# A change to a kernel

A Trainium2 kernel in raw Bass. Each change is traced through the code before it is run; then its result is given, and at the end why.

## The inputs

From the reference program:

~~~python
D_MODEL = 1024
BATCH = 1
SEQ = 1024
DEPTH = 1
CHUNK = 64
D_MIX = D_MODEL
ATT_HEADS = 8
ATT_KV_HEADS = 2
ATT_GROUP = ATT_HEADS // ATT_KV_HEADS
ATT_HEAD_DIM = 64
WINDOW = 128
WINDOW_CHUNKS = WINDOW // CHUNK
ML_HEADS = 4
ML_QK_DIM = 64
ML_V_DIM = 128
ML_CONV = 4
ML_F_BIAS_LO = 3.0
ML_F_BIAS_HI = 6.0
FFN_DIM = 2816
FFN_CONV = 3
EPS = 1e-6
ATT_Q_W = ATT_HEADS * ATT_HEAD_DIM
ATT_KV_W = ATT_KV_HEADS * ATT_HEAD_DIM
ML_QK_W = ML_HEADS * ML_QK_DIM
ML_V_W = ML_HEADS * ML_V_DIM
SPLIT_WIDTHS = (ATT_Q_W, ATT_KV_W, ATT_KV_W, ML_QK_W, ML_QK_W, ML_V_W, ML_V_W, ML_HEADS, ML_HEADS)
IN_W = ATT_Q_W + 2 * ATT_KV_W + 2 * ML_QK_W + 2 * ML_V_W + 2 * ML_HEADS
F_GATE_OFF = IN_W - ML_HEADS
kernel_name = 'hymba_swa_sink_mlstm_convffn'
_drawn_inputs = setup_inputs
def setup_inputs(seed: int = 0) -> dict:
    key = jax.random.key(seed)
    ks = jax.random.split(key, 16)
    f32 = jnp.float32
    def nrm(k, shape, scale):
        return jax.random.normal(k, shape, f32) * scale
    b_in = nrm(ks[3], (DEPTH, IN_W), 0.02)
    b_in = b_in.at[:, F_GATE_OFF:].add(jnp.linspace(ML_F_BIAS_LO, ML_F_BIAS_HI, ML_HEADS, dtype=f32))
    return {
        'x': nrm(ks[0], (BATCH, SEQ, D_MODEL), 1.0),
        'norm1_g': 1.0 + nrm(ks[1], (DEPTH, D_MODEL), 0.02),
        'w_in': nrm(ks[2], (DEPTH, D_MODEL, IN_W), D_MODEL ** -0.5),
        'b_in': b_in,
        'w_qk_conv': nrm(ks[4], (DEPTH, ML_CONV, 2 * ML_QK_W), ML_CONV ** -0.5),
        'b_qk_conv': nrm(ks[5], (DEPTH, 2 * ML_QK_W), 0.02),
        'attn_sinks': nrm(ks[6], (DEPTH, ATT_HEADS), 0.5),
        'g_att_out': 1.0 + nrm(ks[7], (DEPTH, ATT_Q_W), 0.02),
        'g_ml_out': 1.0 + nrm(ks[8], (DEPTH, ML_V_W), 0.02),
        'w_out': nrm(ks[9], (DEPTH, D_MIX, D_MODEL), D_MIX ** -0.5),
        'norm2_g': 1.0 + nrm(ks[10], (DEPTH, D_MODEL), 0.02),
        'w_up': nrm(ks[11], (DEPTH, D_MODEL, 2 * FFN_DIM), D_MODEL ** -0.5),
        'w_ffn_conv': nrm(ks[12], (DEPTH, FFN_CONV, 2 * FFN_DIM), FFN_CONV ** -0.5),
        'b_ffn_conv': nrm(ks[13], (DEPTH, 2 * FFN_DIM), 0.02),
        'w_down': nrm(ks[14], (DEPTH, FFN_DIM, D_MODEL), FFN_DIM ** -0.5),
        'final_g': 1.0 + nrm(ks[15], (D_MODEL,), 0.02),
    }
def setup_inputs(seed=0):
    import zlib
    import numpy as np
    out = dict(_drawn_inputs(seed))
    spreads = {}
    factors = {'b_qk_conv': 4.654,
     'attn_sinks': 8.0,
     'g_att_out': 5.317,
     'g_ml_out': 5.47,
     'norm2_g': 5.164,
     'b_ffn_conv': 5.125,
     'final_g': 2.866}
    for name, (base, spread) in spreads.items():
        noise = np.random.default_rng([zlib.crc32(name.encode()), seed]).standard_normal(out[name].shape)
        drawn = base * np.exp(spread * noise) if base else spread * noise
        out[name] = __import__('jax').numpy.asarray(drawn.astype(out[name].dtype))
    for name, factor in factors.items():
        out[name] = (out[name] * factor).astype(out[name].dtype)
    return out
~~~

## The kernel

This version passes the check below. Parts that the changes do not touch are left out, as marked.

~~~python
from contextlib import ExitStack
import concourse.bass as bass
from concourse import mybir
ALU = mybir.AluOpType
ACT = mybir.ActivationFunctionType
AX_X = mybir.AxisListType.X
F32 = mybir.dt.float32
F32R = mybir.dt.float32r
P = 128
D = 1024
S = 1024
NK = D // P
NT = S // P
HALF = 512
CHUNK = 64
NC = S // CHUNK
EPS = 1e-6
ATT_HEADS = 8
KV_HEADS = 2
HD = 64
ML_HEADS = 4
ML_QK = 64
ML_V = 128
ATT_SCALE = HD ** -0.5
ML_SCALE = ML_QK ** -0.5
# ... lines 26 to 31 left out
AQ, AK, AV, MQ, MK, MV, MO = 0, 4, 5, 6, 8, 10, 14
# ... lines 33 to 66 left out
def hymba_kernel(nc, x, norm1_g, w_in, b_in, w_qk_conv, b_qk_conv, attn_sinks, g_att_out, g_ml_out,
# ... lines 68 to 76 left out
    with ExitStack() as ctx:
# ... lines 78 to 83 left out
        def at(slot, name, shape, dt=F32, extra=0):
            return nc.alloc_sbuf_tensor_at(name, [P, *shape], dt, offset=base + slot * SLOT + extra)
# ... lines 86 to 96 left out
        zq = at(16, "zq", [NC, 4, CHUNK])
        x_in = at(16, "x_in", [NT, D])
        x_hat = at(24, "x_hat", [NT, D])
        junk0 = at(32, "junk0", [D])
        row_a = at(30, "row_a", [S])
        row_b = at(31, "row_b", [S])
        row_c = at(32, "row_c", [S])
        row_d = at(33, "row_d", [S])
        h2_hi_a = at(20, "h2_hi_a", [6, S], F32R)
        h2_b = at(30, "h2_b", [4, S], F32R)
        h2_lo_a = at(43, "h2_lo_a", [6, S], F32R)
        raw = at(34, "raw", [2, D])
        w_hi = [at(36 + 2 * s, f"w_hi{s}", [D], F32R) for s in range(2)]
        w_lo = [at(37 + 2 * s, f"w_lo{s}", [D], F32R) for s in range(2)]
        mix_hi = [at(36 + 2 * s, f"mix_hi{s}", [NK, P], F32R) for s in range(2)]
        mix_lo = [at(37 + 2 * s, f"mix_lo{s}", [NK, P], F32R) for s in range(2)]
        ml_v = at(20, "ml_v", [2, ML_HEADS, ML_V + 1])
        ml_k = at(21, "ml_k", [2, ML_HEADS * ML_QK], extra=64)
        ml_p = at(39, "ml_p", [2, 2, 2, P])
        att_va = at(21, "att_va", [NT, P])
# ... lines 117 to 123 stand in the diff
        decay = at(43, "decay", [ML_HEADS, S])
        qk_acc = at(47, "qk_acc", [2, S])
        reset = at(47, "reset", [S])
        ml_t = at(47, "ml_t", [2, ML_HEADS, P])
        gate_w = at(40, "gate_w", [NK, 2 * ML_HEADS])
        pair_rows = at(41, "pair_rows", [2, P])
        state = at(48, "state", [2, 2, ML_V + 1])
        q_inter = at(49, "q_inter", [2, S])
        h2_f = at(49, "h2_f", [NK, P])
        final_gb = at(50, "final_gb", [D])
        vec_rows = at(49, "vec_rows", [3, P])
        ysq = at(34, "ysq", [D])
        y = [at(s, f"y{n}", [D]) for n, s in enumerate([20, 21, 22, 23, 24, 25, 30, 31])]
# ... lines 137 to 141 left out
        eps = sb("eps", [P, 1])
        one = sb("one", [P, 1])
        ssq = sb("ssq", [P, NT])
        root = sb("root", [P, NT])
# ... lines 146 to 160 left out
        sq_att = sb("sq_att", [P, NC])
        sq_ml = sb("sq_ml", [P, NT, ML_HEADS])
        r_att0 = sb("r_att0", [P, NC])
        r_ml0 = sb("r_ml0", [P, NT * ML_HEADS])
        r_att = sb("r_att", [P, NC])
        r_ml = sb("r_ml", [P, NT, ML_HEADS])
        ss2 = sb("ss2", [P, NT, 2])
        ms2 = sb("ms2", [P, NT])
        ss3 = sb("ss3", [P, NT, 2])
        ms3 = sb("ms3", [P, NT])
        def column(name, n, k=1):
            c = VEC_ROWS[name] + n
            return vec[:, c:c + k]
# ... lines 174 to 180 stand in the diff
            gates_turned gates_t_ready carry_ready decay_arg decay_exp decay_made
            qk_tap qk_made q_inter_made
            wo_hi_made wo_split
            att_scored att_topped att_exped att_summed att_scaled att_v_turned att_v_made
            att_p_turned att_p_made att_done att_kept att_squared dve_step
            ml_scored ml_k_turned ml_v_turned ml_o_turned ml_summed ml_stated
            ml_gate_made ml_v_made ml_k_made ml_p_made ml_state_made ml_den ml_inv ml_divided ml_kept ml_squared ml_ones
            att_folded norm_rooted norm_made
            mix_scaled mix_turned mix_hi_made mix_lo_made out_done x1_added x1_squared x1_mean x1_rooted
            x1_rstd x1_scaled h2_turned h2_f_made h2_hi_made h2_lo_made
            ffn_hi_made ffn_split up_done conv_first conv_tap conv_made silu_made prod_made
            act_hi_made act_split down_done down_added final_g_loaded
            x2_squared x2_mean x2_rooted x2_rstd y_scaled y_made y2_made y_stored""".split()
# ... lines 194 to 206 left out
        def final_scale(i, half):
            c = slice(half * HALF, (half + 1) * HALF)
            return nc.vector.scalar_tensor_tensor(
                out=y[i][:, c].rearrange("p (c t) -> p c t", c=4), in0=x1(i, half), scalar=rstd[:, i:i + 1],
                in1=final_gb[:, c].rearrange("p (c t) -> p c t", c=4), op0=ALU.mult, op1=ALU.mult)
        def keys(n):
            return (0, CHUNK) if n == 0 else ((n - 1) * CHUNK, 2 * CHUNK)
        def x1(i, half):
            if half == 0:
                return zq[:, 2 * i:2 * i + 2, :, :].rearrange("p n j d -> p (n j d)").rearrange("p (c t) -> p c t", c=4)
            return z[:, MV:MV + 4, i * P:(i + 1) * P]
# ... lines 218 to 222 left out
        def _(sp):
# ... lines 224 to 227 left out
            for b in range(1, ZT + 1):
# ... lines 229 to 232 left out
                if j < 4:
                    for kv in range(KV_HEADS):
                        c = (j + 4 * kv) * HD
                        sp.dma_start(dst[:, :, kv * HD:(kv + 1) * HD], w_in_d[:, :, c:c + HD])\
# ... lines 237 to 241 left out
            for k in range(NK):
# ... lines 243 to 246 left out
                if k < 4:
                    kv, a = k // 2, k % 2
                    for pp in range(2):
                        r = (kv * 4 + 2 * pp + a) * HD
                        sp.dma_start(raw[pp * HD:(pp + 1) * HD, (k + 1) % 2, :], w_out_d[r:r + HD, :])\
# ... lines 252 to 255 left out
            for i in range(NT):
                if i < 2:
                    sp.wait_ge(s["ml_squared"], NT)
# ... lines 259 to 266 left out
            def load_group(g, last):
# ... lines 268 to 274 left out
                if not last:
# ... lines 276 to 296 left out
        def _(pool):
            nc.gpsimd.memset(ident[:, :], 0.0).then_inc(s["mem_made"], 1)
            nc.gpsimd.memset(eps[:, :], EPS).then_inc(s["mem_made"], 1)
            nc.gpsimd.memset(one[:, :], 1.0).then_inc(s["mem_made"], 1)
            r = VEC_ROWS
            pool.dma_start(vec_rows[0:NK, 0, :], norm1_g[0, :].rearrange("(n p) -> n p", p=P))\
                .then_inc(s["gain_loaded"], 16)
            pool.dma_start(gate_w[:, :, :], w_in_d[:, :, GATES:GATES + 2 * ML_HEADS]).then_inc(s["gate_w_loaded"], 16)
            pool.wait_ge(s["mem_made"], 1)
            nc.gpsimd.affine_select(out=ident[:, :], in_=ident[:, :], compare_op=ALU.not_equal, fill=1.0,
                                    base=0, pattern=[[-1, P]], channel_multiplier=1).then_inc(s["const_made"], 1)
            nc.gpsimd.memset(raw[:, 0, :], 0.0).then_inc(s["gate_w_cleared"], 1)
            nc.gpsimd.memset(fold[:, :], 0.0).then_inc(s["mem_made"], 1)
            nc.gpsimd.memset(pair_rows[0:ML_HEADS, :, :], 1.0).then_inc(s["mem_made"], 1)
            nc.gpsimd.memset(reset[:, :], 1.0).then_inc(s["mem_made"], 1)
            nc.gpsimd.memset(m_prev[:, :], 0.0).then_inc(s["mem_made"], 1)
            for kv in range(KV_HEADS):
                pool.dma_start(vec_rows[r["b_in"]:r["b_in"] + 4, 0, kv * HD:(kv + 1) * HD],
                               b_in[0, kv * 4 * HD:(kv + 1) * 4 * HD].rearrange("(c d) -> c d", d=HD))\
                    .then_inc(s["vec_loaded"], 16)
            pool.dma_start(vec_rows[r["b_in"] + 4:r["b_in"] + ZT, 0, :], b_in[0, 4 * P:ZT * P].rearrange("(n p) -> n p", p=P))\
                .then_inc(s["vec_loaded"], 16)
            for name, src in (("g2", norm2_g), ("g_ml", g_ml_out), ("b_qk", b_qk_conv),
                              ("b_ffn", b_ffn_conv)):
                rows = src.shape[1] // P
                pool.dma_start(vec_rows[r[name]:r[name] + rows, 0, :], src[0, :].rearrange("(n p) -> n p", p=P))\
                    .then_inc(s["vec_loaded"], 16)
            ga = g_att_out[0, :].rearrange("(v u a d) -> v a u d", v=2, u=2, a=2)
            for kv in range(2):
                pool.dma_start(vec_rows[r["g_att"] + 2 * kv:r["g_att"] + 2 * kv + 2, 0, :]
                               .rearrange("a (u d) -> a u d", u=2), ga[kv]).then_inc(s["vec_loaded"], 16)
            pool.dma_start(vec_rows[r["w_qk"]:r["w_qk"] + 4 * ML_TAPS, 0, :],
                           w_qk_conv[0].rearrange("t (n p) -> (t n) p", p=P)).then_inc(s["vec_loaded"], 16)
            for t in range(FFN_TAPS):
                row = t % 2 * 2 * FT
                pool.dma_start(vec_rows[row:row + 2 * FT, 1 + t // 2, :],
                               w_ffn_conv[0, t, :].rearrange("(n p) -> n p", p=P)).then_inc(s["vec_loaded"], 16)
            for a, col in ((0, 0), (32, ML_HEADS)):
                pool.dma_start(gate_b[a:a + ML_HEADS, :], b_in[0, GATES + col:GATES + col + ML_HEADS]
                               .rearrange("(n a) -> n a", a=1)).then_inc(s["small_loaded"], 16)
            pool.dma_start(sinks[:, :], attn_sinks[0, :].partition_broadcast(P)).then_inc(s["small_loaded"], 16)
            pool.wait_ge(s["mem_made"], 7)
            nc.gpsimd.memset(reset[:, 0:S:P], 0.0).then_inc(s["const_made"], 1)
            for n, off in enumerate((0, 64, -64)):
                if n:
                    pool.wait_ge(s["const_made"], 2 + n)
                nc.gpsimd.affine_select(out=fold[:, :], in_=fold[:, :], compare_op=ALU.not_equal, fill=1.0,
                                        base=off, pattern=[[-1, P]], channel_multiplier=1)\
                    .then_inc(s["const_made"], 1)
            nc.gpsimd.affine_select(out=pair_rows[0:ML_HEADS, :, :].rearrange("h r (e d) -> h r e d", e=2),
# ... lines 347 to 349 left out
                .then_inc(s["const_made"], 1)
            pool.wait_ge(s["x_turned"], 16)
            nc.gpsimd.memset(row_a[0:36, :], 0.0).then_inc(s["const_made"], 1)
            nc.gpsimd.memset(row_c[0:ML_HEADS, :], 0.0).then_inc(s["const_made"], 1)
# ... lines 354 to 359 left out
                pool.dma_start(decay[:, h, :], negmax_d[h, :].partition_broadcast(P))\
                  .then_inc(s["rows_spread"], 16)
                pool.dma_start(q_inter[(h % 2) * 64:(h % 2) * 64 + 64, h // 2, :],
                             inter_d[h, :].partition_broadcast(64)).then_inc(s["rows_spread"], 16)
            for i in range(NT):
                pool.wait_ge(s["decay_exp"], i + 1)
                d = decay[:, :, i * P:(i + 1) * P]
                nc.gpsimd.affine_select(out=d, in_=d, compare_op=ALU.is_ge, fill=0.0, base=0,
                                        pattern=[[0, ML_HEADS], [1, P]], channel_multiplier=-1)\
                    .then_inc(s["decay_made"], 1)
            for n in range(NC):
                _, kw = keys(n)
                pool.wait_ge(s["att_summed"], 3 * n + 3)
# ... lines 373 to 378 stand in the diff
                nc.gpsimd.tensor_tensor(y[i][:, HALF:], y[i][:, HALF:], final_gb[:, HALF:], ALU.mult)\
                    .then_inc(s["y2_made"], 1)
# ... lines 381 to 391 stand in the diff
                half, k = n // NK, n % NK
                if n == 0:
                    act.wait_ge(s["gain_ready"], 1)
                act.wait_ge(s["x_turned"], n + 1)
                nc.scalar.activation(h_hi[:, k, half * HALF:(half + 1) * HALF], x_bank(n), ACT.Copy,
                                     scale=column("g1", k)).then_inc(s["h_hi_made"], 1)
            def weight_high(b):
                if b == 0:
                    act.wait_ge(s["gate_w_spread"], 2)
                else:
                    act.wait_ge(raw_loaded[b % 2], RAW_COUNT[b])
                if b >= 2:
                    act.wait_ge(s["z_done"], b - 1)
# ... lines 405 to 407 left out
            def z_keep(b):
                act.wait_ge(s["z_done"], b + 1)
                src = pz[b % 2]
                if b == 0:
                    act.wait_ge(s["const_made"], 8)
                    act.wait_ge(s["small_loaded"], 48)
# ... lines 414 to 426 left out
                act.wait_ge(s["vec_ready"], 1)
# ... lines 428 to 431 left out
                if j < AK:
                    nc.scalar.activation(zq[:, :, j, :], src[:, :].rearrange("p (n t) -> p n t", t=CHUNK),
# ... lines 434 to 452 left out
            def att_exps(n):
                _, kw = keys(n)
                act.wait_ge(s["att_topped"], 3 * n + 3)
                if n >= 2:
                    act.wait_ge(s["att_p_turned"], n - 1)
                for j in range(4):
                    sc = bank[4 + j // 2][:, (j % 2) * P:(j % 2) * P + kw]
                    nc.scalar.activation(probs[:, n % 2, j, 0:kw], sc, ACT.Exp,
                                         bias=neg_top[:, n % 2, j:j + 1], scale=ATT_SCALE,
                                         accum_out=total[:, n % 2, j:j + 1])
                nc.scalar.activation(sink_e[:, n % 2, :], sink_arg[:, n % 2, :], ACT.Exp).then_inc(s["att_exped"], 1)
            def att_v_keep():
                act.wait_ge(s["att_v_turned"], 1)
                for c, dst in enumerate((att_va[:, 0:4, :], att_va[:, 4:8, :], att_vb[:, 0:4, :], att_vb[:, 4:7, :])):
                    w = dst.shape[1]
                    last = nc.scalar.activation(dst, bank[4 + c][:, 0:w * P].rearrange("p (n d) -> p n d", n=w),
# ... lines 469 to 483 stand in the diff
                nc.scalar.activation(wo_hi[:, k, :], raw[:, (k + 1) % 2, :], ACT.Copy, scale=gain)\
                    .then_inc(s["wo_hi_made"], 1)
# ... lines 486 to 491 stand in the diff
                nc.scalar.activation(ml_v[:, i % 2, :, 0:ML_V], bank[5].rearrange("p (h d) -> p h d", h=ML_HEADS),
                                     ACT.Copy).then_inc(s["ml_v_made"], 1)
            for b in range(ZT + 1):
                if b + 2 <= ZT:
                    weight_high(b + 2)
                if b == ATT_BLOCK - 1:
                    att_v_keep()
                for half in range(2):
                    n = att_step(b + 1, half)
                    if half == 1 and b == ATT_BLOCK - 2:
                        decay_exps()
                    if 0 <= n < NC:
                        att_exps(n)
                    if half == 0:
# ... lines 506 to 511 stand in the diff
                        for m in range(2):
                            silu_qk(conv_step(n) // 8 * 2 + m)
            def ml_gate_keep(i):
                act.wait_ge(s["ml_o_turned"], i + 1)
                if i == 0:
                    act.wait_ge(s["att_done"], NC)
                if i >= 2:
                    act.wait_ge(s["ml_kept"], i - 1)
                nc.scalar.activation(ml_gate[:, i % 2, :, :], bank[6].rearrange("p (h t) -> p h t", h=ML_HEADS),
                                     ACT.Sigmoid).then_inc(s["ml_gate_made"], 1)
            def ml_square(i):
# ... lines 523 to 531 stand in the diff
                nc.scalar.activation(r_ml0[:, i0 * ML_HEADS:i1 * ML_HEADS],
                                     sq_ml[:, i0:i1, :].rearrange("p i h -> p (i h)"), ACT.Sqrt,
                                     bias=eps[:, :], scale=1.0 / ML_V).then_inc(s["norm_rooted"], 1)
            wo_high(0)
            for i in range(NT):
                if i:
                    ml_v_keep(i)
# ... lines 539 to 546 stand in the diff
            norm_roots(0, NORM_TILES)
            act.wait_ge(s["att_folded"], 1)
            nc.scalar.activation(r_att0[:, :], bank[4][:, 0:NC], ACT.Sqrt, bias=eps[:, :],
                                 scale=1.0 / (ATT_HEADS * HD)).then_inc(s["norm_rooted"], 1)
            def mix_high(i):
                act.wait_ge(s["mix_turned"], i + 1)
                if i >= 2:
                    act.wait_ge(s["out_done"], 2 * (i - 1))
                nc.scalar.activation(mix_hi[i % 2][:, :, :].rearrange("p k t -> p (k t)"), pz[1][:, :], ACT.Copy)\
                    .then_inc(s["mix_hi_made"], 1)
            def h2_high(i):
                act.wait_ge(s["h2_f_made"], i + 1)
                t = slice(i * P, (i + 1) * P)
                nc.scalar.activation(h2_hi_a[:, :, t], h2_f[:, 0:6, :], ACT.Copy)
                nc.scalar.activation(h2_b[:, 0:2, t], h2_f[:, 6:8, :], ACT.Copy).then_inc(s["h2_hi_made"], 1)
            def x1_square(i, half):
                act.wait_ge(s["x1_added"], 2 * i + half + 1)
                nc.scalar.activation(x_again[:, i % 2, half * HALF:(half + 1) * HALF]
                                     .rearrange("p (c t) -> p c t", c=4), x1(i, half), ACT.Square,
                                     accum_out=ss2[:, i, half:half + 1]).then_inc(s["x1_squared"], 1)
            def x1_root(i):
                act.wait_ge(s["x1_mean"], i + 1)
                nc.scalar.activation(root[:, i:i + 1], ms2[:, i:i + 1], ACT.Sqrt, bias=eps[:, :], scale=1.0 / D)\
# ... lines 570 to 577 left out
            act.wait_ge(s["ml_squared"], NT)
# ... lines 579 to 591 left out
            def group(g, first, last):
# ... lines 593 to 625 left out
                if not last:
# ... lines 627 to 629 left out
                if not last:
# ... lines 631 to 638 left out
            for i in range(NT):
                if i:
                    act.wait_ge(s["x2_squared"], i)
                for half in range(2):
                    act.wait_ge(s["down_added"], 16 * (GROUPS - 1) + 2 * i + half + 1)
                    last = nc.scalar.activation(ysq[:, half * HALF:(half + 1) * HALF]
                                                .rearrange("p (c t) -> p c t", c=4), x1(i, half), ACT.Square,
                                                accum_out=ss3[:, i, half:half + 1])
                last.then_inc(s["x2_squared"], 1)
                act.wait_ge(s["x2_mean"], i + 1)
                nc.scalar.activation(root[:, i:i + 1], ms3[:, i:i + 1], ACT.Sqrt, bias=eps[:, :], scale=1.0 / D)\
# ... lines 650 to 655 left out
        def _(dve):
# ... lines 657 to 661 left out
            dve.wait_ge(s["gain_turned"], 1)
            nc.vector.tensor_copy(vec[:, 0:NK], bank[7][:, 0:NK]).then_inc(s["gain_ready"], 1)
            def spread_gates():
                dve.wait_ge(s["gate_w_loaded"], 16)
# ... lines 666 to 670 left out
            def x_scale(i):
                dve.wait_ge(s["x_rooted"], i + 1)
                nc.vector.reciprocal(rstd[:, i:i + 1], root[:, i:i + 1]).then_inc(s["x_rstd"], 1)
                dve.wait_ge(s["x_rstd"], i + 1)
                nc.vector.tensor_scalar(x_hat[:, i, :], x_in[:, i, :], rstd[:, i:i + 1], None, ALU.mult)\
                    .then_inc(s["x_scaled"], 1)
            def h_low(n):
# ... lines 678 to 680 left out
                nc.vector.scalar_tensor_tensor(out=h_lo[:, k, t], in0=x_bank(n), scalar=column("g1", k),
                                               in1=h_hi[:, k, t].bitcast(F32), op0=ALU.mult, op1=ALU.subtract)\
# ... lines 683 to 691 left out
            dve.wait_ge(s["vec_turned"], 3)
            nc.vector.tensor_copy(vec[:, NK:VEC_A], bank[4][:, NK:VEC_A])
            nc.vector.tensor_copy(vec[:, VEC_A:VEC_A + VEC_B], bank[5][:, 0:VEC_B])
            nc.vector.tensor_copy(vec[:, VEC_A + VEC_B:VECS], bank[6][:, 0:VEC_C]).then_inc(s["vec_ready"], 1)
# ... lines 696 to 705 left out
            def gate_sums(a, b, c, b32, c32, d32):
# ... lines 707 to 709 left out
                row(nc.vector.tensor_tensor_scan(d32, reset[32:36, :], b32, 0.0, ALU.mult, ALU.add), ROW_CUM)
# ... lines 711 to 714 left out
            def gate_maxima(a, b, c, d):
# ... lines 716 to 722 left out
                row(nc.vector.tensor_scalar(d, d, -1.0, None, ALU.mult), ROW_NEGMAX)
            def conv_tap(m):
# ... lines 725 to 727 left out
                if back == 0:
# ... lines 729 to 731 left out
                    nc.vector.tensor_scalar(qk_acc[:, n % 2, :], z[:, j, :], w, column("b_qk", n), ALU.mult,
                                            ALU.add).then_inc(s["qk_tap"], 1)
                else:
                    dve.wait_ge(s["qk_tap"], m)
                    nc.vector.scalar_tensor_tensor(out=qk_acc[:, n % 2, back:], in0=z[:, j, 0:S - back], scalar=w,
                                                   in1=qk_acc[:, n % 2, back:], op0=ALU.mult, op1=ALU.add)\
                        .then_inc(s["qk_tap"], 1)
            def scale_q(n):
                dve.wait_ge(s["qk_made"], n + 1)
                dve.wait_ge(s["rows_spread"], 16 * 8)
                nc.vector.scalar_tensor_tensor(out=q_inter[:, n, :], in0=q_inter[:, n, :], scalar=ML_SCALE,
                                               in1=z[:, MQ + n, :], op0=ALU.mult, op1=ALU.mult)\
                    .then_inc(s["q_inter_made"], 1)
            def decay_args():
# ... lines 746 to 750 left out
                for n in range(2):
                    last = nc.vector.tensor_copy(gates_t[:, n, :, :], turned[:, :, 32 * n:32 * n + ML_HEADS])
                last.then_inc(s["gates_t_ready"], 1)
# ... lines 754 to 759 left out
                dve.wait_ge(s["small_loaded"], 48)
                for a in range(2):
                    rows = slice(a * 64, (a + 1) * 64)
                    nc.vector.tensor_copy(sink[rows, :], sinks[rows, a:ATT_HEADS:2])
                    last = nc.vector.tensor_scalar(neg_sink[rows, :], sinks[rows, a:ATT_HEADS:2], -1.0, None,
                                                   ALU.mult)
                after(last)
            def att_top(n):
                _, kw = keys(n)
                u = n % 2
                dve.wait_ge(s["att_scored"], n + 1)
                for kv in range(KV_HEADS):
                    sc = bank[4 + kv][:, 0:256].rearrange("p (g t) -> p g t", g=2)[:, :, 0:kw]
                    last = nc.vector.tensor_reduce(top[:, u, 2 * kv:2 * kv + 2], sc, AX_X, ALU.max)
                last.then_inc(s["att_topped"], 1)
                dve.wait_ge(s["att_topped"], 3 * n + 1)
                nc.vector.scalar_tensor_tensor(out=neg_top[:, u, :], in0=top[:, u, :], scalar=-ATT_SCALE,
                                               in1=neg_sink[:, :], op0=ALU.mult, op1=ALU.min)\
# ... lines 778 to 790 left out
            def att_p_keep(n):
                _, kw = keys(n)
                u = n % 2
                dve.wait_ge(s["att_p_turned"], n + 1)
# ... lines 795 to 798 left out
            def att_keep(n):
                dve.wait_ge(s["att_done"], n + 1)
                nc.vector.tensor_copy(zq[:, n, :, :],
                                      bank[7][:, 0:256].rearrange("p (j d) -> p j d", j=4))\
                    .then_inc(s["att_kept"], 1)
            def wo_low(k):
                dve.wait_ge(s["wo_hi_made"], k + 1)
                gain = column("g_att", k) if k < 4 else column("g_ml", k - 4)
                nc.vector.scalar_tensor_tensor(out=wo_lo[:, k, :], in0=raw[:, (k + 1) % 2, :], scalar=gain,
                                               in1=wo_hi[:, k, :].bitcast(F32), op0=ALU.mult, op1=ALU.subtract)\
                    .then_inc(s["wo_split"], 1)
            def ml_ones():
                dve.wait_ge(s["att_done"], NC)
                for b in range(2):
                    last = nc.vector.memset(ml_v[:, b, :, ML_V:ML_V + 1], 1.0)
                last.then_inc(s["ml_ones"], 1)
            def ml_weigh(i):
# ... lines 816 to 819 left out
                for e in range(2):
                    last = nc.vector.scalar_tensor_tensor(
                        out=ml_p[:, i % 2, e, :, :], in0=bank[2 + e][:, 0:256].rearrange("p (r t) -> p r t", r=2),
                        scalar=ML_SCALE, in1=decay[:, e:ML_HEADS:2, i * P:(i + 1) * P], op0=ALU.mult, op1=ALU.mult)
                last.then_inc(s["ml_p_made"], 1)
# ... lines 825 to 827 left out
                w = decay[:, :, (i + 1) * P - 1:(i + 1) * P].to_broadcast([P, ML_HEADS, ML_QK])
                nc.vector.tensor_tensor(ml_k[:, i % 2, :].rearrange("p (h d) -> p h d", h=ML_HEADS),
                                        bank[4][:, 0:256].rearrange("p (h d) -> p h d", h=ML_HEADS), w, ALU.mult)\
                    .then_inc(s["ml_k_made"], 1)
            for b in range(ZT + 1):
                for half in range(2):
                    n = att_step(b + 1, half)
                    if 0 <= n < NC:
# ... lines 836 to 838 left out
                    if 0 <= n - 2 < NC:
                        att_p_keep(n - 2)
                    if 0 <= n - 3 < NC:
# ... lines 842 to 846 left out
                    if 0 <= n < NC:
# ... lines 848 to 856 left out
            def ml_carry(i):
# ... lines 858 to 861 left out
                for r in range(2):
                    new = state[:, (i + 1) % 2, r, :]
                    add = bank[7][:, r * 256:r * 256 + ML_V + 1]
                    if i == 0:
                        nc.vector.tensor_copy(new, add).then_inc(s["ml_state_made"], 1)
                    else:
                        nc.vector.scalar_tensor_tensor(out=new, in0=state[:, i % 2, r, :],
                                                       scalar=carry[:, r, i:i + 1], in1=add, op0=ALU.mult,
                                                       op1=ALU.add).then_inc(s["ml_state_made"], 1)
            def ml_out(i):
                u = i % 2
                dve.wait_ge(s["ml_summed"], i + 1)
                num = pz[0][:, :].rearrange("p (e c) -> p e c", e=2)[:, :, 0:2 * (ML_V + 1)]\
                    .rearrange("p e (r c) -> p e r c", r=2)
                d4 = den[:, u, :].rearrange("p (e r) -> p e r", e=2)
                nc.vector.scalar_tensor_tensor(out=d4, in0=num[:, :, :, ML_V], scalar=-1.0,
                                               in1=gates_t[:, 1, i, :].rearrange("p (r e) -> p e r", r=2),
                                               op0=ALU.mult, op1=ALU.max).then_inc(s["ml_den"], 1)
                dve.wait_ge(s["ml_den"], 2 * i + 1)
                nc.vector.tensor_tensor(d4, num[:, :, :, ML_V], d4, ALU.max).then_inc(s["ml_den"], 1)
# ... lines 882 to 895 stand in the diff
            def mix_scale(i):
                dve.wait_ge(s["norm_made"], 2 if i < NORM_TILES else 3)
                for n in (2 * i, 2 * i + 1):
                    v = zq[:, n, :, :]
                    nc.vector.tensor_scalar(v, v, r_att[:, n:n + 1], None, ALU.mult)
                v = z[:, MV:MV + 4, i * P:(i + 1) * P]
                nc.vector.tensor_tensor(v, v, r_ml[:, i, :].unsqueeze(2).to_broadcast([P, ML_HEADS, P]), ALU.mult)\
                    .then_inc(s["mix_scaled"], 1)
            def mix_low(i):
                dve.wait_ge(s["mix_hi_made"], i + 1)
                nc.vector.tensor_tensor(mix_lo[i % 2][:, :, :].rearrange("p k t -> p (k t)"), pz[1][:, :],
                                        mix_hi[i % 2][:, :, :].rearrange("p k t -> p (k t)").bitcast(F32),
                                        ALU.subtract).then_inc(s["mix_lo_made"], 1)
# ... lines 909 to 916 left out
            def x1_scale(i):
# ... lines 918 to 921 left out
                nc.vector.reciprocal(rstd[:, i:i + 1], root[:, i:i + 1]).then_inc(s["x1_rstd"], 1)
# ... lines 923 to 925 left out
                for half in range(2):
                    last = nc.vector.tensor_scalar(x_hat2[:, half * HALF:(half + 1) * HALF]
                                                   .rearrange("p (c t) -> p c t", c=4), x1(i, half),
                                                   rstd[:, i:i + 1], None, ALU.mult)
                last.then_inc(s["x1_scaled"], 1)
            def h2_low(i):
# ... lines 932 to 934 left out
                for half in range(2):
                    k = slice(half * 4, half * 4 + 4)
                    last = nc.vector.tensor_tensor(h2_f[:, k, :], h2_bank(i, half).rearrange("p (k t) -> p k t", k=4),
                                                   column("g2", half * 4, 4).unsqueeze(2).to_broadcast([P, 4, P]),
                                                   ALU.mult)
                last.then_inc(s["h2_f_made"], 1)
# ... lines 941 to 943 left out
                nc.vector.tensor_tensor(h2_b[:, 2:4, t], h2_f[:, 6:8, :], h2_b[:, 0:2, t].bitcast(F32), ALU.subtract)\
                    .then_inc(s["h2_lo_made"], 1)
            def up_low(m):
                dve.wait_ge(s["ffn_hi_made"], m + 1)
                nc.vector.tensor_tensor(w_lo[m][:, :], raw[:, m, :], w_hi[m][:, :].bitcast(F32), ALU.subtract)\
                    .then_inc(s["ffn_split"], 1)
            ml_carry(0)
            wo_low(0)
            for i in range(NT):
                if i + 1 < NT:
                    ml_weigh(i + 1)
                if i == NT - 1:
                    dve.wait_ge(s["norm_rooted"], 2)
# ... lines 957 to 969 stand in the diff
                if i + 1 < NT:
                    mix_low(i + 1)
                if i + 2 < NT:
                    mix_scale(i + 2)
                add_x(i, 0)
                if i == NT - 1:
                    up_low(0)
                if i >= 1:
                    h2_low(i - 1)
                add_x(i, 1)
                x1_scale(i)
            up_low(1)
            h2_low(NT - 1)
            def group(g, first, last):
# ... lines 984 to 987 left out
                def taps(m):
# ... lines 989 to 992 left out
                    nc.vector.scalar_tensor_tensor(out=dst[:, 1:], in0=pz[up][:, 0:S - 1],
                                                   scalar=vec[:, bass.ds(c + (VEC_A + 2 * FT), 1)], in1=dst[:, 1:],
                                                   op0=ALU.mult, op1=ALU.add).then_inc(s["conv_tap"], 1)
                    dve.wait_ge(s["conv_tap"], 4 * g + m + 1)
                    nc.vector.scalar_tensor_tensor(out=dst[:, 2:], in0=pz[up][:, 0:S - 2],
                                                   scalar=vec[:, bass.ds(c + VEC_A, 1)], in1=dst[:, 2:],
                                                   op0=ALU.mult, op1=ALU.add).then_inc(s["conv_made"], 1)
                def product(pair):
                    dve.wait_ge(s["silu_made"], 2 * g + pair + 1)
                    dve.wait_ge(s["conv_made"], 4 * g + 2 * pair + 2)
                    nc.vector.tensor_tensor(conv_g[:, pair, :], conv_g[:, pair, :], conv_u[:, pair, :], ALU.mult)\
# ... lines 1004 to 1022 left out
                if not last:
                    low(6, w_lo[0][:, :], w_hi[0][:, :])
                taps(2)
                if not last:
# ... lines 1027 to 1044 left out
            def finish(i):
# ... lines 1046 to 1049 left out
                nc.vector.reciprocal(rstd[:, i:i + 1], root[:, i:i + 1]).then_inc(s["x2_rstd"], 1)
# ... lines 1051 to 1060 left out
        def _(pe):
            mm = nc.tensor.matmul
            pe.wait_ge(s["const_made"], 1)
            pe.wait_ge(s["gain_loaded"], 16)
            nc.tensor.transpose(bank[7][:, 0:NK], vec_rows[0:NK, 0, :], ident[0:NK, 0:NK]).then_inc(s["gain_turned"], 1)
            def turn_x(i, features):
                pe.wait_ge(s["x_scaled"], i + 1)
                for k in features:
                    if i == 0 and k == NK - 1:
                        pe.wait_ge(s["gain_ready"], 1)
# ... lines 1071 to 1078 left out
            def project(dst, hi, lo, xs, halves=(0, 1), beside=None, parts_made=None):
                for k in range(NK):
# ... lines 1081 to 1086 left out
                    for w, v, first, last in ((hi, xh, k == 0, False), (hi, xl, False, False),
                                              (lo, xh, False, k == NK - 1)):
                        for h in halves:
                            ins = mm(dst[:, h * HALF:(h + 1) * HALF], w[:, c], v[:, h * HALF:(h + 1) * HALF],
                                     start=first, stop=last)
# ... lines 1092 to 1109 left out
            pe.wait_ge(s["vec_loaded"], 16 * 13)
            for n, rows in enumerate((VEC_A, VEC_B, VEC_C)):
                nc.tensor.transpose(bank[4 + n][:, 0:rows], vec_rows[0:rows, n, :], ident[0:rows, 0:rows])\
                    .then_inc(s["vec_turned"], 1)
# ... lines 1114 to 1146 left out
            def score(n):
# ... lines 1148 to 1152 left out
                for u in range(2):
                    for kv in range(KV_HEADS):
                        rows = slice(kv * HD, (kv + 1) * HD)
                        ins = mm(bank[4 + kv][:, u * P:u * P + kw],
                                 zq[rows, n, 2 * u:2 * u + 2, :].rearrange("p c t -> p (c t)"),
                                 z[rows, AK, k0:k0 + kw], start=True, stop=True)
                ins.then_inc(s["att_scored"], 1)
            def turn_probs(n):
# ... lines 1161 to 1166 left out
                ins.then_inc(s["att_p_turned"], 1)
            def attend(n):
                _, kw = keys(n)
                pe.wait_ge(s["att_p_made"], n + 1)
                if n:
                    pe.wait_ge(s["att_kept"], n)
                v = att_vb[:, n // 2 - 1, :] if n and n % 2 == 0 else att_va[:, n // 2, :]
                for j in range(4):
                    kv = j // 2
                    ins = mm(bank[7][:, j * HD:(j + 1) * HD], probs_t[0:kw, n % 2, j, :],
                             v[0:kw, kv * HD:(kv + 1) * HD], start=True, stop=True)
                ins.then_inc(s["att_done"], 1)
            def attention(block):
                def beside(half):
# ... lines 1181 to 1183 left out
                    if 0 <= n < NC:
                        score(n)
                    if 0 <= n - 3 < NC:
                        attend(n - 3)
                    if 0 <= n - 2 < NC:
# ... lines 1189 to 1192 left out
            def ml_score(i):
# ... lines 1194 to 1211 left out
                for h in range(ML_HEADS):
                    ins = nc.tensor.transpose(bank[5][:, h * P:(h + 1) * P], z[:, MV + h, t], ident[:, :])
                ins.then_inc(s["ml_v_turned"], 1)
            def ml_turn_gate(i):
                if i:
                    pe.wait_ge(s["ml_gate_made"], i)
# ... lines 1218 to 1223 left out
            def ml_state(i):
# ... lines 1225 to 1228 left out
                else:
                    pe.wait_ge(s["att_kept"], NC)
                for h in range(ML_HEADS):
                    rows = slice((h % 2) * 64, (h % 2) * 64 + 64)
                    ins = mm(bank[7][rows, (h // 2) * 256:(h // 2) * 256 + ML_V + 1],
                             ml_k[:, i % 2, h * ML_QK:(h + 1) * ML_QK], ml_v[:, i % 2, h, :], start=True, stop=True)
                ins.then_inc(s["ml_stated"], 1)
            def ml_sum(i):
                pe.wait_ge(s["ml_p_made"], i + 1)
                pe.wait_ge(s["ml_v_made"], i + 1)
                if i:
                    pe.wait_ge(s["ml_divided"], 2 * i)
                    pe.wait_ge(s["ml_state_made"], 2 * i)
                    pe.wait_ge(s["q_inter_made"], 2)
                for h in range(ML_HEADS):
                    rows = slice((h % 2) * 64, (h % 2) * 64 + 64)
                    c = (h % 2) * HALF + (h // 2) * (ML_V + 1)
                    dst = pz[0][:, c:c + ML_V + 1]
                    ins = mm(dst, ml_p[:, i % 2, h % 2, h // 2, :], ml_v[:, i % 2, h, :], start=True, stop=i == 0)
# ... lines 1248 to 1251 left out
            def turn_mix(i):
                pe.wait_ge(s["mix_scaled"], i + 1)
                if i:
                    pe.wait_ge(s["mix_lo_made"], i)
                for n in (2 * i, 2 * i + 1):
                    for kv in range(2):
                        dst = pz[1][:, 2 * kv * P:(2 * kv + 2) * P].rearrange("p (a t) -> p a t", a=2)
                        c = (n % 2) * CHUNK
                        nc.tensor.transpose(dst[:, :, c:c + CHUNK],
                                            zq[:, n, 2 * kv:2 * kv + 2, :].rearrange("p j d -> p (j d)"), ident[:, :])
                for h in range(ML_HEADS):
                    ins = nc.tensor.transpose(pz[1][:, (4 + h) * P:(5 + h) * P], z[:, MV + h, i * P:(i + 1) * P],
                                              ident[:, :])
                ins.then_inc(s["mix_turned"], 1)
# ... lines 1266 to 1285 left out
                    pe.wait_ge(s["h2_f_made"], i)
                for k in range(NK):
                    ins = nc.tensor.transpose(h2_bank(i, k // 4)[:, k % 4 * P:(k % 4 + 1) * P],
                                              x_hat2[:, k * P:(k + 1) * P], ident[:, :])
                ins.then_inc(s["h2_turned"], 1)
            for b in range(ATT_BLOCK, ZT + 1):
                z_block(b, attention(b))
            ml_turn_gate(0)
            ml_state(0)
            for i in range(NT):
                if i + 1 < NT:
                    ml_score(i + 1)
                    ml_turn_gate(i + 1)
                if i == NT - 1:
# ... lines 1300 to 1309 stand in the diff
                def beside():
                    if i:
                        turn_h2(i - 1)
                out_project(i, beside)
            def up(g, m):
                q = (0, 1, 2, 3)[m]
                pe.wait_ge(s["ffn_split"], 6 * g + q + 1)
                pe.wait_ge(s["conv_made"], 4 * g + m - 1)
                u = m % 2
                project(pz[u], w_hi[u], w_lo[u], h2).then_inc(s["up_done"], 1)
            def down_parts(dst, k, n, first, last):
                i, c = n // 2, slice((n % 2) * HALF, (n % 2 + 1) * HALF)
                ah, al = (v[:, k, i * P:(i + 1) * P] for v in (act_hi, act_lo))
                mm(dst, ah, wd_hi[:, k, c], start=first, stop=False)
                mm(dst, ah, wd_lo[:, k, c], start=False, stop=False)
                return mm(dst, al, wd_hi[:, k, c], start=False, stop=last)
# ... lines 1326 to 1395 left out
~~~

## The check

Each version is built for the chip and then run in the instruction-level simulator with its race detector on. The run must end, and the outputs must be finite and agree with the reference within bounds. A version can fail by a data race, a semaphore race, a deadlock, NaN or inf, wrong values, a read of memory that it has not written, or a refusal by the build. The simulator fills memory that was never written with NaN and refuses most reads of bytes that still belong to an earlier tile. The race detector takes semaphore waits and drains, with what follows from them, as order. Queue order serves between TensorE's matmuls and transposes, except in the row-tile case below; on another engine it does not order a compute instruction's write after an earlier compute instruction's read, whatever the distance. It also counts as data races, when nothing orders them, two engines on one PSUM bank and 32-partition quadrant, reads included; two matmuls from different row tiles of one tiling mode into one bank and quadrant; and two Pool instructions in which different Q7 cores both read or both write the same 16 partitions, the cores being counted from each operand's start partition. A wait on an engine's compute instruction covers its earlier compute instructions. Most reads of SBUF or PSUM bytes last written under another tensor's name are refused, padding included.

## Change 1, to the kernel above

~~~diff
--- before.py
+++ after.py
@@ -117,7 +117,8 @@
         att_vb = at(42, "att_vb", [NT - 1, P])
         probs = at(40, "probs", [2, 4, P])
         probs_t = at(41, "probs_t", [2, 4, P])
-        junk2 = at(40, "junk2", [512])
+        ml_squares = at(40, "ml_squares", [ML_HEADS, P])
+        att_squares = at(20, "att_squares", [4, HD])
         ml_gate = at(42, "ml_gate", [2, ML_HEADS, P])
         x_again = at(40, "x_again", [2, D])
         x_hat2 = at(42, "x_hat2", [D])
@@ -174,7 +175,7 @@
         pz = [ctx.enter_context(nc.psum_tensor(f"pz{s}", [P, 2 * HALF], F32)) for s in range(2)]
         pd = [ctx.enter_context(nc.psum_tensor(f"pd{s}", [P, HALF], F32)) for s in range(4)]
         bank = [pz[0][:, 0:HALF], pz[0][:, HALF:], pz[1][:, 0:HALF], pz[1][:, HALF:]] + [p[:, :] for p in pd]
-        names = """vec_loaded gain_loaded gain_turned gain_ready small_loaded gate_w_loaded const_made mem_made vec_turned vec_ready
+        names = """table_loaded vec_loaded gain_loaded gain_turned gain_ready small_loaded gate_w_loaded const_made mem_made vec_turned vec_ready
             x_squared x_mean x_rooted x_rstd x_scaled x_turned h_hi_made h_lo_made
             gate_w_cleared gate_w_spread z_hi_made z_split z_done z_evac
             gi_ready gf_ready f_abs f_exp f_ln row_step inter_made floor_made rows_stored rows_spread
@@ -373,6 +374,11 @@
                 p = probs[:, n % 2, :, 0:kw]
                 nc.gpsimd.tensor_tensor(p, p, inv[:, n % 2, :].unsqueeze(2).to_broadcast([P, 4, kw]), ALU.mult)\
                     .then_inc(s["att_scaled"], 1)
+            for i in range(NT):
+                pool.wait_ge(s["ml_divided"], 2 * i + 2)
+                pool.wait_ge(s["ml_gate_made"], i + 1)
+                nc.gpsimd.tensor_tensor(z[:, MV:MV + 4, i * P:(i + 1) * P], ml_t[:, i % 2, :, :],
+                                        ml_gate[:, i % 2, :, :], ALU.mult).then_inc(s["ml_kept"], 1)
             pool.wait_ge(s["final_g_loaded"], 16)
             for i in range(NT - 1):
                 pool.wait_ge(s["y_scaled"], i + 1)
@@ -381,11 +387,14 @@
         @block.scalar
         def _(act):
             act.wait_ge(s["mem_made"], 3)
+            nc.scalar.activation(root[:, 0:1], eps[:, :], ACT.Sqrt).then_inc(s["table_loaded"], 1)
             def x_square(i):
                 act.wait_ge(x_loaded[i], 16)
                 nc.scalar.activation(junk0[:, :], x_in[:, i, :], ACT.Square, accum_out=ssq[:, i:i + 1])\
                     .then_inc(s["x_squared"], 1)
                 act.wait_ge(s["x_squared"], i + 1)
+                if i == 0:
+                    act.wait_ge(s["table_loaded"], 1)
                 nc.scalar.activation(root[:, i:i + 1], ssq[:, i:i + 1], ACT.Sqrt, bias=eps[:, :], scale=1.0 / D)\
                     .then_inc(s["x_rooted"], 1)
             def h_high(n):
@@ -469,15 +478,13 @@
                                                 ACT.Copy)
                 last.then_inc(s["att_v_made"], 1)
             def att_square(n):
+                act.wait_ge(s["att_kept"], n + 1)
                 if n == 0:
-                    act.wait_ge(s["att_kept"], NC)
-                    act.wait_ge(s["att_p_turned"], NC)
+                    act.wait_ge(s["att_scored"], 5)
                 else:
                     act.wait_ge(s["att_squared"], n)
-                if n >= 6:
-                    act.wait_ge(s["ml_squared"], n // 3 - 1)
-                nc.scalar.activation(junk2[:, n % 2 * 256:(n % 2 + 1) * 256].rearrange("p (j d) -> p j d", j=4),
-                                     zq[:, n, :, :], ACT.Square, accum_out=sq_att[:, n:n + 1]).then_inc(s["att_squared"], 1)
+                nc.scalar.activation(att_squares[:, :, :], zq[:, n, :, :], ACT.Square,
+                                     accum_out=sq_att[:, n:n + 1]).then_inc(s["att_squared"], 1)
             def wo_high(k):
                 act.wait_ge(wo_loaded[(k + 1) % 2], WO_COUNT[k])
                 gain = column("g_att", k) if k < 4 else column("g_ml", k - 4)
@@ -486,6 +493,8 @@
             def ml_v_keep(i):
                 act.wait_ge(s["ml_v_turned"], i + 1)
                 act.wait_ge(s["ml_ones"], 1)
+                if i == 0:
+                    act.wait_ge(s["att_squared"], NC)
                 if i >= 2:
                     act.wait_ge(s["ml_stated"], i - 1)
                     act.wait_ge(s["ml_summed"], i - 1)
@@ -506,6 +515,8 @@
                         z_keep(b)
                         if b == 3:
                             gate_exps()
+                    if 0 <= n - 5 < NC:
+                        att_square(n - 5)
                     if n == 20:
                         ml_v_keep(0)
                     if n >= 0 and conv_step(n) in (7, 15):
@@ -523,9 +534,8 @@
                 act.wait_ge(s["ml_kept"], i + 1)
                 if i:
                     act.wait_ge(s["ml_squared"], i)
-                act.wait_ge(s["att_squared"], min(3 * i + 6, NC))
                 for h in range(ML_HEADS):
-                    last = nc.scalar.activation(junk2[:, h * P:(h + 1) * P], z[:, MV + h, i * P:(i + 1) * P], ACT.Square,
+                    last = nc.scalar.activation(ml_squares[:, h, :], z[:, MV + h, i * P:(i + 1) * P], ACT.Square,
                                                 accum_out=sq_ml[:, i, h:h + 1])
                 last.then_inc(s["ml_squared"], 1)
             def norm_roots(i0, i1):
@@ -539,8 +549,6 @@
                 ml_gate_keep(i)
                 if i + 1 < NK:
                     wo_high(i + 1)
-                for n in range(3 * i, min(3 * i + 3, NC)):
-                    att_square(n)
                 if 0 <= i - 1 < NORM_TILES:
                     ml_square(i - 1)
             act.wait_ge(s["ml_squared"], NORM_TILES)
@@ -882,14 +890,12 @@
                 dve.wait_ge(s["ml_den"], 2 * i + 2)
                 nc.vector.reciprocal(inv_den[:, u, :], den[:, u, :]).then_inc(s["ml_inv"], 1)
                 dve.wait_ge(s["ml_inv"], i + 1)
+                if i >= 2:
+                    dve.wait_ge(s["ml_kept"], i - 1)
                 for e in range(2):
                     nc.vector.tensor_tensor(ml_t[:, u, e:ML_HEADS:2, :], num[:, e, :, 0:ML_V],
                                             inv_den[:, u, 2 * e:2 * e + 2].unsqueeze(2).to_broadcast([P, 2, ML_V]),
                                             ALU.mult).then_inc(s["ml_divided"], 1)
-                dve.wait_ge(s["ml_divided"], 2 * i + 2)
-                dve.wait_ge(s["ml_gate_made"], i + 1)
-                nc.vector.tensor_tensor(z[:, MV:MV + 4, i * P:(i + 1) * P], ml_t[:, u, :, :],
-                                        ml_gate[:, u, :, :], ALU.mult).then_inc(s["ml_kept"], 1)
             def norms(i0, i1):
                 nc.vector.reciprocal(r_ml[:, i0:i1, :].rearrange("p i h -> p (i h)"),
                                      r_ml0[:, i0 * ML_HEADS:i1 * ML_HEADS]).then_inc(s["norm_made"], 1)
@@ -957,13 +963,13 @@
                     nc.vector.reciprocal(r_att[:, :], r_att0[:, :]).then_inc(s["norm_made"], 1)
                     norms(0, NORM_TILES)
                     mix_scale(0)
+                    mix_scale(1)
+                    mix_low(0)
                 ml_out(i)
                 if i + 1 < NK:
                     wo_low(i + 1)
                 if i + 2 < NT:
                     ml_carry(i + 1)
-            mix_low(0)
-            mix_scale(1)
             dve.wait_ge(s["norm_rooted"], 3)
             norms(NORM_TILES, NT)
             for i in range(NT):
@@ -1300,10 +1306,10 @@
                     pe.wait_ge(s["att_squared"], NC)
                     pe.wait_ge(s["ml_k_made"], NT)
                     mm(bank[4][:, 0:NC], fold[:, :], sq_att[:, :], start=True, stop=True).then_inc(s["att_folded"], 1)
+                    turn_mix(0)
                 ml_sum(i)
                 if i + 2 < NT:
                     ml_state(i + 1)
-            turn_mix(0)
             for i in range(NT):
                 if i + 1 < NT:
                     turn_mix(i + 1)
~~~

### Trace

1. The hunks in order.
 - `junk2` at slot 40 goes. `ml_squares` (slot 40, 4·128·4 = 2048 bytes) and `att_squares` (slot 20, 4·64·4 = 1024 bytes) come.
 - A semaphore `table_loaded` is added.
 - Pool gains the product `ml_t`·`ml_gate` into `z`, with `ml_kept`.
 - ACT gains a `Sqrt` of `eps` into `root[:, 0:1]`, and a wait before the real root.
 - `att_square(n)` waits `att_kept` n+1, `att_scored` 5 for n = 0, then `att_squared` n, and writes `att_squares`.
 - `ml_v_keep(0)` gains a wait on `att_squared` NC.
 - `att_square(n - 5)` moves into the ACT block loop, before `ml_v_keep(0)`.
 - `ml_square` writes `ml_squares` and loses its `att_squared` wait; the old square calls go.
 - DVE `ml_out` loses the product and waits `ml_kept` i-1 from i = 2.
 - DVE issues `mix_scale(1)` and `mix_low(0)` before `ml_out(7)`; PE issues `turn_mix(0)` before `ml_sum(7)`.

2. Table warm-up. Does the dummy write to `root[:, 0:1]` collide with the real one? `act.wait_ge(s["mem_made"], 3)` precedes it. The three memsets `ident`, `eps`, `one` lead the Pool stream, although `mem_made` has later increments too; all are Pool instructions, so a count of 3 comes with `eps` written. The real root for i = 0 waits `table_loaded` 1. DVE reads `root` after `x_rooted`. Closed.

3. Pool product. Operands `ml_t`, `ml_gate` and `z` are SBUF, all 128 partitions, so the GpSimd ban on PSUM does not apply. For i = 0 Pool waits `ml_divided` 2 and `ml_gate_made` 1; for i = 3, 8 and 4; for i = 7, 16 and 8. DVE increments `ml_divided` twice per tile, so the numbers agree. Can Pool overwrite `z` before PE transposed the values? `ml_divided` follows `ml_summed`, which follows `ml_v_made` and so `ml_v_turned`. Closed.

4. Reuse of `ml_t`. `ml_out(2)` writes half 0 after `ml_kept` 1, `ml_out(7)` writes half 1 after `ml_kept` 6; Pool product 5 is the sixth. `ml_gate_keep(i)` waits `ml_kept` i-1 likewise. `ml_square(i)` reads `z` after `ml_kept` i+1. `mix_scale` on DVE rewrites `z` after `norm_made`, which comes after the squares and hence the product. Closed.

5. `ml_squares` on slot 40. `probs` lies there too, read last by the PE transposes before `att_p_turned` 16. `ml_square(0)` follows `ml_kept` 1, whose chain runs through `ml_gate_made`, and `ml_gate_keep(0)` waits `att_done` NC, later than those transposes. Successive squares wait `ml_squared` i. Within one call the four writes go to separate h rows. Closed.

6. `att_squares` on slot 20. Who else uses those bytes? `ml_v = at(20, "ml_v", [2, ML_HEADS, ML_V + 1])` starts at the same offset. One head is 129·4 = 516 bytes, so `ml_v[:, 0, 0, :]` takes bytes 0 to 515 and its ones column is bytes 512 to 515. `att_squares` takes bytes 0 to 1023, so that column lies inside it; the next column, at 1028, lies outside. Only the h = 0, b = 0 column is shared.

7. Who writes that column? `ml_ones` on DVE: `dve.wait_ge(s["att_done"], NC)`, then `memset(ml_v[:, b, :, ML_V:ML_V + 1], 1.0)`. The new wait `act.wait_ge(s["att_squared"], NC)` stands in `ml_v_keep(0)`, on ACT, and orders the copy of columns 0 to 127 only. Does anything order the DVE memset against the ACT squares?

8. ACT by hand. At n = 5 it runs `att_square(0)`; at n = 15, after `att_exps(15)`, `att_square(10)`; at n = 18, 19 and 20, squares 13, 14 and 15, and straight after the last, `ml_v_keep(0)`, which waits `ml_ones` 1. So `ml_ones` has to be issued without needing any ACT event after `att_square(15)`.

9. DVE and PE by hand. `att_done` 16 needs `att_p_made` 16, which needs the probabilities of n = 15, from ACT at n = 15. Nothing printed in that chain asks for squares 14 or 15. Square 14 waits `att_kept` 15 and `att_squared` 14; square 15 waits `att_kept` 16. The call site of `ml_ones` is in left-out lines, so two placements are tested.
 - After `att_keep(15)` on DVE: `att_kept` 16 does not cover the memset, so square 15 and the memset have no order either way.
 - Before `att_keep(15)`: `att_kept` 16 covers the memset, so square 15 follows it and overwrites the one with a squared value; yet square 14 needs only `att_kept` 15 and is still unordered with the memset.
 An unseen DVE wait on `att_squared` is not expected: in the old code all squares came after the ACT block loop, behind `ml_v_keep(0)`, which itself needs `ml_ones`, so such a wait before `ml_ones` would have blocked.

10. Consequence. DVE and ACT are independent streams which synchronise only by semaphores, as the Trainium skill's big-picture page states. Two engines write bytes 512 to 515 of slot 20 with nothing between: a data race. If the square lands last, the column holds another name's data when `ml_state(0)` or `ml_sum(0)` reads `ml_v`, a later refusal.

11. The first square. `att_scored` 5 guards slot 20 against its earlier holder; the deciding lines about that holder are left out, so nothing is concluded.

12. Moved mix steps. PE: `turn_mix(0)` writes `pz[1]`, banks 2 and 3, after `mix_scaled` 1. DVE's `ml_weigh(7)`, the last reader of those banks, was issued at i = 6, before `mix_scale(0)`, so the wait covers it. `mix_low(0)` waits `mix_hi_made` 1 before `ml_out(7)`; a cycle would need ACT to put `mix_high(0)` behind `ml_square(7)`. The call of `mix_high(0)` is left out, so this stays undecided, and it comes later than step 10 in any case.

13. Weighing. The collision of `att_squares` with the ones column is met at the end of attention, before any mix step, on either placement of `ml_ones`. The stale-name read and the possible cycle come after it. The forecast is a data race between the DVE memset in `ml_ones` and the ACT squares 14 or 15.

Verdict before the run: it fails with a data race (chance of passing: 4 in 100).

### Result

The version failed with a data race.

~~~text
RaceCondition: Single-core race (core 0)
WRITE(ml_v_80) without proper synchronization with prior op WRITE(att_squares_88) which is Activation instruction #185, but this WRITE is only synchronized with Activation instructions through #182.
Prior Instruction I-822 : ACT Activation wait:S[att_squared]>=13 out=[dt.float32@att_squares_88_set:[[256, 128], [1, 256]], dt.float32@sq_att_set+13:[[16, 128], [1, 1]]] in=[dt.float32@zq_60_set+3328:[[4096, 128], [1, 256]], 0, 1, 0] func=ActivationFunctionType.Square  update:S[att_squared]++1
Current Instruction I-1811 : DVE Memset wait:S[att_done]>=16 out=[dt.float32@ml_v_80_set+128:[[1032, 128], [129, 4]]] mode=Const constant=1065353216 
~~~

## Trying a fix

Steps 6 to 9 found it: `ml_v_80` column 128 lies in `att_squares_88`, and the memset is ordered through Activation #182, not #185, square 13. A repair must leave floats 128 and 257 unwritten; a DVE wait could deadlock. The longer span needs `att_scored` 6.

~~~diff
--- before.py
+++ after.py
@@ -119,5 +119,5 @@
         probs_t = at(41, "probs_t", [2, 4, P])
         ml_squares = at(40, "ml_squares", [ML_HEADS, P])
-        att_squares = at(20, "att_squares", [4, HD])
+        att_squares = at(20, "att_squares", [2, ML_V + 1])
         ml_gate = at(42, "ml_gate", [2, ML_HEADS, P])
         x_again = at(40, "x_again", [2, D])
@@ -481,8 +481,9 @@
                 act.wait_ge(s["att_kept"], n + 1)
                 if n == 0:
-                    act.wait_ge(s["att_scored"], 5)
+                    act.wait_ge(s["att_scored"], 6)
                 else:
                     act.wait_ge(s["att_squared"], n)
-                nc.scalar.activation(att_squares[:, :, :], zq[:, n, :, :], ACT.Square,
+                nc.scalar.activation(att_squares[:, :, 0:ML_V], zq[:, n, :, :].rearrange("p j d -> p (j d)")
+                                     .rearrange("p (a t) -> p a t", a=2), ACT.Square,
                                      accum_out=sq_att[:, n:n + 1]).then_inc(s["att_squared"], 1)
             def wo_high(k):
~~~

The squares now fill floats 0 to 127 and 129 to 256, so the memset's columns 128 and 257 stay clear. Float 256 is likely a key that scores 4 and 5 read; count 6 covers both, and `att_exps(5)` already implies it on ACT, so it cannot block. `ml_v_keep(0)` still follows square 15. The main risk is step 12: `mix_low(0)` before `ml_out(7)` deadlocks if a left-out line puts `mix_high(0)` behind `ml_square(7)`. Chance of passing: 66 in 100.

The patched version passed the check.

The run confirms that the squares clear of column 128 pass in the simulator, without step 12's deadlock; the patched version was not run on a chip. The patch cures the fault and gives up nothing. "must leave floats 128 and 257 unwritten" is too strong: the failing span ended at 255, and a wait on `att_squared` in `ml_ones` might do. That it "could deadlock", and count 6, rest on left-out lines; no run tested 6 alone.

## Why change 1 failed

Two writes to the same bytes from different engines need synchronization, or their order is open; the message reports a pair without it. The Trainium skill's big-picture page calls unsynced concurrent access a real hazard, so a chip could keep a square in place of the 1.0 (not run). Before the change the squares went to `junk2` in slot 40, so no square reached the ones column.

The trace in hindsight. Steps 6 to 9 decided it: the shared column, then a memset that the last squares are not ordered with.

Step 9 weighed only squares 14 and 15, and so step 13's forecast is too narrow. It says "the ACT squares 14 or 15"; the message names square 13, which waits for `att_kept` 14 and is likewise unordered.

Step 9 rested on the left-out call site of `ml_ones`. Step 11 rested on left-out lines about slot 20's earlier holder, and step 12 on the unseen call of `mix_high(0)`. The patched version keeps the moved mix steps and passes, so step 12's cycle does not arise in the simulator. For step 11 it passes with the longer span behind `att_scored` 6. The stale-name read of step 10 goes with the shared column; the other shared bytes are rewritten by `ml_v_keep(0)` after its wait on `att_squared` NC.

To carry over. When a scratch buffer moves onto another tensor's bytes, list every engine that reads or writes the shared bytes, small constant fills included, and find what orders each access, or keep the bytes apart. A wait added on one writer's engine does not by itself order another engine's write.
